# A change to a kernel

A Trainium2 kernel in raw Bass. Each change is traced through the code before it is run; then its result is given, and at the end why.

## The inputs

From the reference program:

~~~python
D_MODEL = 1024
BATCH = 1
SEQ = 512
DEPTH = 1
CHUNK = 128
SGU_HEADS = 8
SGU_HEAD_DIM = D_MODEL // SGU_HEADS
SGU_WIDTH = SGU_HEADS * SGU_HEAD_DIM
POOL_WINDOWS = (2, 4, 8, 16)
POOL_GROUPS = len(POOL_WINDOWS)
POOL_WIDTH = D_MODEL
POOL_GROUP_DIM = POOL_WIDTH // POOL_GROUPS
N_BRANCHES = 2
SPLIT_SGU = 2 * SGU_WIDTH
SPLIT_POOL = SPLIT_SGU + POOL_WIDTH
IN_WIDTH = SPLIT_POOL + N_BRANCHES * D_MODEL
N_EXPERTS = 16
N_EXPERT_GROUPS = 4
EXPERTS_PER_GROUP = N_EXPERTS // N_EXPERT_GROUPS
TOP_K = 2
D_EXPERT = D_MODEL // 2
N_MOD = 6
EPS = 1e-6
kernel_name = 'hybrid_sgu_pool_grouped_moe_adaln'
_drawn_inputs = setup_inputs
def setup_inputs(seed: int = 0) -> dict:
    key = jax.random.key(seed)
    ks = jax.random.split(key, 24)
    f32 = jnp.float32
    nrm = lambda k, shape, s: jax.random.normal(k, shape, f32) * s
    L, D = DEPTH, D_MODEL
    return {
        'x': nrm(ks[0], (BATCH, SEQ, D), 1.0),
        'c': nrm(ks[1], (BATCH, D), 1.0),
        'w_ada': nrm(ks[2], (L, D, N_MOD * D), 0.5 * D ** -0.5),
        'b_ada': nrm(ks[3], (L, N_MOD * D), 0.02),
        'norm_mix_g': 1.0 + nrm(ks[4], (L, D), 0.02),
        'w_in': nrm(ks[5], (L, D, IN_WIDTH), D ** -0.5),
        'v_norm_g': 1.0 + nrm(ks[6], (L, SGU_WIDTH), 0.02),
        'sgu_w': nrm(ks[7], (L, SGU_HEADS, CHUNK, CHUNK), CHUNK ** -0.5),
        'sgu_b': 1.0 + nrm(ks[8], (L, SGU_HEADS, CHUNK), 0.1),
        'pool_w': nrm(ks[9], (L, POOL_GROUPS, POOL_GROUP_DIM, POOL_GROUP_DIM), POOL_GROUP_DIM ** -0.5),
        'pool_scale': 1.0 + nrm(ks[10], (L, POOL_WIDTH), 0.1),
        'w_branch_a': nrm(ks[11], (L, SGU_WIDTH, D), SGU_WIDTH ** -0.5),
        'w_branch_b': nrm(ks[12], (L, POOL_WIDTH, D), POOL_WIDTH ** -0.5),
        'w_out': nrm(ks[13], (L, D, D), D ** -0.5),
        'norm_ffn_g': 1.0 + nrm(ks[14], (L, D), 0.02),
        'router_w': nrm(ks[15], (D, N_EXPERTS), D ** -0.5),
        'router_bias': nrm(ks[16], (N_EXPERTS,), 0.01),
        'w_exp_gate': nrm(ks[17], (L, N_EXPERTS, D, D_EXPERT), D ** -0.5),
        'w_exp_up': nrm(ks[18], (L, N_EXPERTS, D, D_EXPERT), D ** -0.5),
        'w_exp_down': nrm(ks[19], (L, N_EXPERTS, D_EXPERT, D), D_EXPERT ** -0.5),
        'final_norm_g': 1.0 + nrm(ks[20], (D,), 0.02),
    }
def setup_inputs(seed=0):
    import zlib
    import numpy as np
    out = dict(_drawn_inputs(seed))
    spreads = {}
    factors = {'norm_mix_g': 6.159,
     'v_norm_g': 17.753,
     'final_norm_g': 8.116,
     'norm_ffn_g': 8.0,
     'router_bias': 4.248}
    for name, (base, spread) in spreads.items():
        noise = np.random.default_rng([zlib.crc32(name.encode()), seed]).standard_normal(out[name].shape)
        drawn = base * np.exp(spread * noise) if base else spread * noise
        out[name] = jnp.asarray(drawn.astype(out[name].dtype))
    for name, factor in factors.items():
        out[name] = (out[name] * factor).astype(out[name].dtype)
    return out
~~~

## The kernel

This version passes the check below. Parts that the changes do not touch are left out, as marked.

~~~python
from contextlib import ExitStack
import concourse.bass as bass
from concourse import mybir
F32 = mybir.dt.float32
F32R = mybir.dt.float32r
I32 = mybir.dt.int32
ALU = mybir.AluOpType
ACT = mybir.ActivationFunctionType
AX_X = mybir.AxisListType.X
ds = bass.ds
P = 128
SEQ = 512
NT = SEQ // P
D = 1024
ND = D // P
NH = 8
E = 16
# ... lines 18 to 22 left out
CH = 2048
CC = CH // ND
RING_A = 4
RING = 6
# ... lines 27 to 29 left out
RAW_V = RAW_ADA
RAW_G = RAW_V + G0
ADA_PLACE = (0, 1, 2, 3, 5, 6, 8, 9)
V_PLACE = (4, 7, 10, 11)
V_SPLIT = (0, 2, 1, 3)
# ... lines 35 to 43 stand in the diff
    w_a = A["w_branch_a"][0].rearrange("(k p) n -> p k n", p=P)
    w_b = A["w_branch_b"][0].rearrange("(k p) n -> p k n", p=P)
    w_out = A["w_out"][0].rearrange("(k p) n -> p k n", p=P)
    w_gate = A["w_exp_gate"][0].rearrange("e (k p) f -> e p k f", p=P)
    w_up = A["w_exp_up"][0].rearrange("e (k p) f -> e p k f", p=P)
# ... lines 49 to 51 left out
    hf_dram = nc.dram_tensor("hf_rows", (SEQ, D), F32, kind="Internal").ap()
    y_dram = nc.dram_tensor("expert_rows", (2 * SEQ, D), F32, kind="Internal").ap()
    hf_out = hf_dram.rearrange("(t p) d -> p t d", p=P)
    y_pairs = y_dram.rearrange("(t p two) d -> t p (two d)", p=P, two=2)
    ctx = ExitStack()
    with ctx:
        def sb(name, shape, dt=F32):
            return ctx.enter_context(nc.sbuf_tensor(name, shape, dt))
        def sem(name):
            return ctx.enter_context(nc.semaphore(name))
        ps = ctx.enter_context(nc.psum_tensor("ps", [P, 8, 512], F32))
        ident = sb("ident", [P, P])
        ones = sb("ones", [P, P])
        before = sb("before", [P, P])
        signal = sb("signal", [1, RING, E])
        raw = sb("raw", [P, RING, CH])
        wsplit = sb("wsplit", [P, RING, 2, CH], F32R)
        with nc.sbuf_tensor("hT", [P, 2, ND, SEQ], F32R) as hT:
            pass
# ... lines 71 to 77 stand in the diff
        work = sb("work", [P, 5 * D])
        mx = sb("mx", [P, NT * D])
        tmp = sb("tmp", [P, 2 * D])
        iota1 = sb("iota1", [P, P])
        before_r = sb("before_r", [P, P], F32R)
# ... lines 83 to 100 left out
        info = sb("info", [P, NT, E, 4], F32R)
        base = sb("base", [P, TILES_MAX])
        expert_of = sb("expert_of", [P, 32], I32)
        weights_of = sb("weights_of", [P, 2, TILES_MAX], I32)
        row_w = sb("row_w", [P, TILES_MAX])
# ... lines 106 to 113 stand in the diff
        v = raw[:, 4:6, :].rearrange("p s c -> p (s c)")
        macc_a = raw[:, 4, :].rearrange("p (b n) -> p b n", n=512)
        xT_late = raw[:, 5, :].rearrange("p (k n) -> p k n", n=SEQ)
        macc_b = raw[:, 4:6, :].rearrange("p s c -> p (s c)")
        hf = raw[:, 4:6, :].rearrange("p s (t d) -> p (s t) d", d=D)
        shf, gff = raw[:, 0, 0:D], raw[:, 0, D:2 * D]
        ya = wsplit[:, 2:4, :, :].rearrange("p s a (b n) -> p s (a b) n", n=SEQ)
        yb = wsplit[:, 4:6, :, :].rearrange("p s a (b n) -> p s (a b) n", n=SEQ)
# ... lines 122 to 124 left out
        rows_c = raw[0:48, 5, D:D + P]
        gm = tmp[:, 0:D]
        hg = work[:, 0:D]
        y = work[:, D:2 * D]
        act_g = work[:, 2 * D:2 * D + FE]
        a_t = work[:, 2 * D + FE:3 * D]
# ... lines 131 to 139 stand in the diff
        x_in = [sem(f"x_in{t}") for t in range(NT)]
        wnat_in, bsb_in, router_in, bb_in = map(sem, ("wnat_in", "bsb_in", "router_in", "bb_in"))
        bias_in, wpool_in, gff_in, x_again = map(sem, ("bias_in", "wpool_in", "gff_in", "x_again"))
        landed = [sem(f"landed{s}") for s in range(RING)]
        hi_ready, lo_ready, chunk_used, ada_used, ada_step = map(
            sem, ("hi_ready", "lo_ready", "chunk_used", "ada_used", "ada_step"))
        consts, pool_step, causal, cols_t, cols_ready, c_ready = map(
            sem, ("consts", "pool_step", "causal", "cols_t", "cols_ready", "c_ready"))
        maccb_zero, rms_ready, xT_saved = map(sem, ("maccb_zero", "rms_ready", "xT_saved"))
        ws_t, ws_ready, squares, xhat_ready, xT_t, mod_mm, mod_ready, gain_ready = map(
            sem, ("ws_t", "ws_ready", "squares", "xhat_ready", "xT_t", "mod_mm", "mod_ready", "gain_ready"))
        h_aff, h_hi, h_lo = map(sem, ("h_aff", "h_hi", "h_lo"))
        chain, rooted = sem("chain"), sem("rooted")
        v_gelu, v_centred, v_square, v_ready, u_ready = map(
            sem, ("v_gelu", "v_centred", "v_square", "v_ready", "u_ready"))
        s_mm, ya_f, ya_hi, ya_lo = map(sem, ("s_mm", "ya_f", "ya_hi", "ya_lo"))
        z_ready, pooled_ready, mix_mm, yb_hi, yb_lo = map(
            sem, ("z_ready", "pooled_ready", "mix_mm", "yb_hi", "yb_lo"))
        gate_ready, merge_a, merge_t, merge_b, m_hi, m_lo = map(
            sem, ("gate_ready", "merge_a", "merge_t", "merge_b", "m_hi", "m_lo"))
        row_mm, row_ready, o_tile, x2_half = map(sem, ("row_mm", "row_ready", "o_tile", "x2_half"))
        sq2, hf_scaled, hf_ready, hf_saved, hf_t, hfT_ready, logits_mm, expd, mask_ready, pos_mm, tiles_ready = map(
            sem, ("sq2", "hf_scaled", "hf_ready", "hf_saved", "hf_t", "hfT_ready", "logits_mm", "expd", "mask_ready",
                  "pos_mm", "tiles_ready"))
        sel_ready, idx_mm, idx_ready, gathered, hg_t, hg_hi, hg_lo = map(
            sem, ("sel_ready", "idx_mm", "idx_ready", "gathered", "hg_t", "hg_hi", "hg_lo"))
        silu_ready, a_ready, a_trans, aT_hi, aT_lo, y_ready, dest_ready, scattered = map(
            sem, ("silu_ready", "a_ready", "a_trans", "aT_hi", "aT_lo", "y_ready", "dest_ready", "scattered"))
        gfin_in, fin_x, fin_sq, fin_gain, fin_rms_ready, fin_ready, fin_scaled, out_done = map(
# ... lines 169 to 177 stand in the diff
        z0, win_a, win_b = (mx[:, i * (16 + SEQ):(i + 1) * (16 + SEQ)] for i in range(3))
        z = (z0, tmp[:, 0:16 + SEQ])
        pooled = mx[:, 2048:4096].rearrange("p (b k n) -> p b k n", b=2, k=2)
        sig_a = tmp[:, 0:D].rearrange("p (b n) -> p b n", b=2)
# ... lines 182 to 198 left out
        sub_ready = sem("sub_ready")
        def mix_hi(act, activation, i):
            for j in range(2):
                m = 2 * (3 - i) + j
                act.wait_ge(mix_mm, 2 * i + j + 1)
                activation(yb[:, 0, m, :], ps[:, 2 * i + j, :], ACT.Copy,
                           scale=cols[:, 24 + m:25 + m]).then_inc(yb_hi, 1)
        def mix_lo(dve, V, i):
            for j in range(2):
                m = 2 * (3 - i) + j
                dve.wait_ge(yb_hi, 2 * i + j + 1)
                V.scalar_tensor_tensor(out=yb[:, 1, m, :], in0=ps[:, 2 * i + j, :], scalar=cols[:, 24 + m:25 + m],
                                       in1=yb[:, 0, m, :].bitcast(F32), op0=ALU.mult,
                                       op1=ALU.subtract).then_inc(yb_lo, 1)
        def turned(act, activation, t):
            for half in range(2):
# ... lines 215 to 217 left out
                activation(hfT[:, t % 2, 4 * half:4 * half + 4, :].rearrange("p k m -> p (k m)"),
                           ps[:, 5 * (t % 2) + half, :], ACT.Copy).then_inc(hfT_ready, 1)
# ... lines 220 to 232 left out
        def wait_reg(engine, semaphore, value, least=1):
            if not isinstance(value, int):
                value = engine.to_reg(value)
            engine.wait_ge(semaphore, least)
            engine.wait_ge(semaphore, value)
        @block.sync
        def _(sp):
            def load(slot, src, k):
                sp.dma_start(raw[:, slot, :].rearrange("p (k n) -> p k n", k=k), src).then_inc(landed[slot], 16)
# ... lines 242 to 246 left out
            for t in range(NT):
                sp.dma_start(x_tiles[:, t, :], x_rows[:, t, :]).then_inc(x_in[t], 16)
# ... lines 249 to 265 left out
            sp.wait_ge(lo_ready, 1)
# ... lines 267 to 271 left out
            sp.wait_ge(lo_ready, 2)
# ... lines 273 to 279 left out
            for n in range(U0, G0):
                if n < U0 + 2:
                    sp.wait_ge(ada_used, n - U0 + 7)
                else:
                    sp.wait_ge(lo_ready, n - RING_A + 1)
# ... lines 285 to 290 left out
            sp.dma_start(raw[:, 4, :].rearrange("p (a n) -> p a n", n=256),
                         A["pool_w"][0].rearrange("g (k p) n -> p (g k) n", p=P)).then_inc(wpool_in, 16)
            with sp.Fori(0, 4) as q:
                for j, (w, c0) in enumerate(((w_in, 3 * D), (w_a, 0), (w_in, 4 * D), (w_b, 0))):
                    wait_reg(sp, lo_ready, q * 4 + (P0 + 1 + j))
                    wait_reg(sp, ada_used, q * 4 + (5 + j))
                    load(j, w[:, :, ds(q * CC + c0, CC)], ND)
                for j in range(4):
                    wait_reg(sp, lo_ready, q * 4 + (G0 + 1 + j))
                    load(j, w_ada[:, :, ds(q * (4 * CC) + (2 * D + j * CC), CC)], ND)
# ... lines 301 to 306 left out
            sp.wait_ge(lo_ready, O0 + 1)
            sp.dma_start(gff, A["norm_ffn_g"][0].partition_broadcast(P)).then_inc(gff_in, 16)
            for c in range(2):
                sp.wait_ge(lo_ready, M0 - 1 + c)
                load(c + 2, w_gate[0, :, 4 * c:4 * c + 4, :], 4)
            load(1, w_gate[1, :, 4:8, :], 4)
            for c in range(2):
                sp.wait_ge(lo_ready, M0 + 1 + c)
# ... lines 315 to 323 left out
            for c in range(2):
                sp.wait_ge(lo_ready, M0 + 3 + c)
                load(c + 4, w_down[0, :, 2 * c:2 * c + 2, :], 2)
            def part(i, table, chunks, source):
                new = sp.value_load(weights_of[0:1, 0, ds(table, 1)], min_val=0, max_val=1)
                again = sp.value_load(weights_of[0:1, 1, ds(table, 1)], min_val=0, max_val=1)
                with sp.If(new > 0):
                    for c in chunks:
                        wait_reg(sp, lo_ready, i * 6 + (25 + c))
                        src, k = source(c)
                        load(c, src.rearrange("a p k f -> (a p) k f"), k)
                with sp.If(again > 0):
                    for c in chunks:
                        wait_reg(sp, lo_ready, i * 6 + (25 + c))
                        sp.dma_start(signal[:, c, :], A["router_bias"]).then_inc(landed[c], 16)
            sp.wait_ge(tiles_ready, 1)
            tiles = sp.value_load(expert_of[0:1, 31:32], min_val=0, max_val=7) + E
            with sp.Fori(2, tiles) as i:
                e = sp.value_load(expert_of[0:1, ds(i, 1)], min_val=0, max_val=E - 1)
                e_prev = sp.value_load(expert_of[0:1, ds(i - 1, 1)], min_val=0, max_val=E - 1)
                part(i, i, range(4), lambda c: ((w_gate if c < 2 else w_up)[ds(e, 1), :, 4 * (c % 2):4 * (c % 2) + 4, :],
                                                4))
                part(i, i - 1, range(4, RING), lambda c: (w_down[ds(e_prev, 1), :, 2 * (c - 4):2 * (c - 4) + 2, :], 2))
            e = sp.value_load(expert_of[0:1, ds(tiles - 1, 1)], min_val=0, max_val=E - 1)
# ... lines 348 to 358 stand in the diff
            sp.wait_ge(out_done, 16 * NT)
        @block.gpsimd
        def _(pool):
            g = nc.gpsimd
# ... lines 363 to 388 left out
            for h in range(NH):
                pool.wait_ge(ya_hi, h + 1)
                g.tensor_tensor(ya[:, 1, h, :], u[:, h, :], ya[:, 0, h, :].bitcast(F32),
                                ALU.subtract).then_inc(ya_lo, 1)
# ... lines 393 to 396 left out
            def gather(j):
                wait_reg(pool, idx_ready, j + 1)
                wait_reg(pool, hg_t, j, 0)
                g.indirect_dma_start(out=hg, out_offset=None, in_=hf_dram,
                                     in_offset=bass.IndirectOffsetOnAxis(ap=tok_idx[:, 0:1], axis=0),
                                     bounds_check=SEQ - 1, oob_is_err=False).then_inc(gathered, 16)
            def scatter(j):
                wait_reg(pool, y_ready, j + 1)
                wait_reg(pool, dest_ready, j + 1)
                g.indirect_dma_start(out=y_dram, out_offset=bass.IndirectOffsetOnAxis(ap=dest_now[:, 0:1], axis=0),
                                     in_=y, in_offset=None, bounds_check=2 * SEQ - 1,
                                     oob_is_err=False).then_inc(scattered, 16)
            for c in range(2):
                pool.wait_ge(hi_ready, M0 + c + 1)
                pool.wait_ge(lo_ready, M0 + c)
                g.tensor_tensor(wsplit[:, c + 2, 1, :], raw[:, c + 2, :], wsplit[:, c + 2, 0, :].bitcast(F32),
                                ALU.subtract).then_inc(lo_ready, 1)
# ... lines 414 to 419 left out
            g.memset(hg, 0.0).then_inc(hg_zero, 1)
            pool.wait_ge(hg_zero, 1)
            for j in range(4):
                gather(j)
            pool.wait_ge(y_zero, 16 * NT)
# ... lines 425 to 446 stand in the diff
        @block.scalar
        def _(act):
            A_ = nc.scalar.activation
            def hi(n, slot, count, used=None):
                act.wait_ge(landed[slot], count)
                if used is not None:
                    act.wait_ge(chunk_used, used)
                A_(wsplit[:, n, 0, :], raw[:, slot, :], ACT.Copy).then_inc(hi_ready, 1)
# ... lines 455 to 463 left out
            for t in range(NT):
# ... lines 465 to 467 left out
                A_(raw[:, 5, 0:D], x_tiles[:, t, :], ACT.Square, accum_out=stats[:, t:t + 1]).then_inc(squares, 1)
# ... lines 469 to 471 left out
            for t in range(NT):
                A_(x_tiles[:, t, :], x_tiles[:, t, :], ACT.Copy, scale=stats[:, t:t + 1]).then_inc(xhat_ready, 1)
            act.wait_ge(xT_t, NT)
            for b in range(2):
                A_(xT_late[:, 2 * b:2 * b + 2, :], ps[:, 2 * b:2 * b + 2, :], ACT.Copy).then_inc(xT_saved, 1)
# ... lines 477 to 481 left out
            def h_high(k):
                x_k = ps[:, 4 + k, :] if k < 4 else xT_late[:, k - 4, :]
                act.wait_ge(h_aff, k + 1)
                A_(hT[:, 0, k, :], x_k, ACT.Copy).then_inc(h_hi, 1)
# ... lines 486 to 498 left out
            for n in range(V0, G0):
# ... lines 500 to 502 left out
                if n < U0 and n % 2:
                    act.wait_ge(chunk_used, n + 1)
# ... lines 505 to 508 left out
                if n == U0:
                    for t in range(NT):
# ... lines 511 to 513 left out
                        A_(wsplit[:, 2, 0, 0:D], v[:, t * D:(t + 1) * D], ACT.Square,
                           accum_out=stats[:, 20 + t:21 + t]).then_inc(v_square, 1)
                if n == U0 + 1:
                    act.wait_ge(ws_t, 1)
                    act.wait_ge(y_zero, 16 * NT)
                    A_(wsT, ps[:, 6:8, :].rearrange("p b n -> p (b n)"), ACT.Copy).then_inc(ws_ready, 1)
                    act.wait_ge(ws_ready, 1)
                    act.dma_start(bsb, A["sgu_b"][0].rearrange("h i -> (h i)").partition_broadcast(P)).then_inc(bsb_in, 16)
                if U0 <= n < P0:
                    act.wait_ge(chunk_used, n + 1)
# ... lines 524 to 527 left out
                if n == P0:
                    for h in range(NH):
# ... lines 530 to 532 left out
                        A_(ya[:, 0, h, :], u[:, h, :], ACT.Copy).then_inc(ya_hi, 1)
                if n > P0 + 1:
                    mix_hi(act, A_, n - P0 - 2)
                if n >= P0:
                    i = n - P0
                    act.wait_ge(chunk_used, n + 1)
                    act.wait_ge(ya_lo, NH)
                    act.wait_ge(s_mm, NH)
                    for j in range(2):
                        if i:
                            act.wait_ge(pooled_ready, 2 * i + j - 1)
                        A_(z[j][:, 16:], ps[:, 2 * i + j, :], ACT.Copy).then_inc(z_ready, 1)
            mix_hi(act, A_, 2)
            mix_hi(act, A_, 3)
            with act.Fori(0, 4) as q:
                def hi_next(j):
                    act.wait_ge(landed[(j + 1) % 4], (q * 2 + (RAW_G // 4 + 1 + (2 if j == 3 else 0))) * 16)
                    act.wait_ge(chunk_used, q * 4 + (G0 + j))
                    A_(wsplit[:, (j + 1) % 2, 0, :], raw[:, (j + 1) % 4, :], ACT.Copy).then_inc(hi_ready, 1)
                hi_next(0)
                act.wait_ge(chunk_used, q * 4 + (G0 + 1))
# ... lines 554 to 557 left out
                act.wait_ge(chunk_used, q * 4 + (G0 + 3))
# ... lines 559 to 561 left out
            act.wait_ge(chunk_used, G0 + 15)
            for k in range(ND):
                act.wait_ge(merge_b, k + 1)
                A_(hT[:, 0, k, :], merged[:, k, :], ACT.Copy).then_inc(m_hi, 1)
# ... lines 566 to 570 left out
            for t in range(NT):
# ... lines 572 to 575 left out
                A_(hf[:, t, :], x_tiles[:, t, :], ACT.Square, accum_out=stats[:, 24 + t:25 + t]).then_inc(sq2, 1)
# ... lines 577 to 585 left out
            def rows_hi(j):
                act.wait_ge(hg_t, j + 1)
                A_(hgT[:, 0, :, :].rearrange("p k m -> p (k m)"), ps[:, 2:4, :].rearrange("p b n -> p (b n)"),
                   ACT.Copy).then_inc(hg_hi, 1)
            def silu(i, gate_used):
                act.wait_ge(chunk_used, gate_used)
                act.wait_ge(a_ready, i)
                A_(act_g, ps[:, 0, :], ACT.Silu).then_inc(silu_ready, 1)
            def a_hi(i):
                act.wait_ge(a_trans, i + 1)
                A_(aT[:, 0, :, :].rearrange("p k m -> p (k m)"), ps[:, 4, :], ACT.Copy).then_inc(aT_hi, 1)
            def tile(i, gate_used):
                def hi_c(c):
                    act.wait_ge(landed[c], (i + (2, 2, 3, 3, 2, 2)[c] + (13 if c < 4 else 0)) * 16)
                    act.wait_ge(chunk_used, i * 6 + (31 + c))
                    A_(wsplit[:, c, 0, :], raw[:, c, :], ACT.Copy).then_inc(hi_ready, 1)
# ... lines 602 to 614 left out
            tiles = act.value_load(expert_of[0:1, 31:32], min_val=0, max_val=7) + E
            with act.Fori(2, tiles - 1) as i:
                tile(i, i * 6 + 32)
            def last_hi(c):
                act.wait_ge(landed[c], tiles * 16 + 14 * 16)
                act.wait_ge(chunk_used, tiles * 6 + (25 + c))
                A_(wsplit[:, c, 0, :], raw[:, c, :], ACT.Copy).then_inc(hi_ready, 1)
            last_hi(0)
            silu(tiles - 1, tiles * 6 + 26)
# ... lines 624 to 636 stand in the diff
                   accum_out=stats[:, 28 + t:29 + t]).then_inc(fin_sq, 1)
                if t % 2:
                    act.wait_ge(fin_sq, t + 1)
                    A_(root[:, t - 1:t + 1], stats[:, 27 + t:29 + t], ACT.Sqrt, bias=eps_col[:, 0:1],
# ... lines 641 to 645 left out
            A_(x_tiles[:, 2, :], scaled, ACT.Copy, scale=stats[:, 30:31]).then_inc(fin_scaled, 1)
            act.wait_ge(fin_scaled, 1)
            act.dma_start(out_rows[:, 2, :], x_tiles[:, 2, :]).then_inc(out_done, 16)
        @block.vector
        def _(dve):
            V = nc.vector
            steps = [0]
            def step(ins):
                steps[0] += 1
                ins.then_inc(chain, 1)
            def done():
                dve.wait_ge(chain, steps[0])
            def lo(n, slot):
                V.tensor_tensor(wsplit[:, n, 1, :], raw[:, slot, :], wsplit[:, n, 0, :].bitcast(F32),
                                ALU.subtract).then_inc(lo_ready, 1)
# ... lines 661 to 663 left out
            def inv_rms(col, n):
                m, yv, sq = stats[:, col:col + n], nrm[:, 0:n], nrm[:, NT:NT + n]
                yi, mi = nrm[:, 0:n].bitcast(I32), m.bitcast(I32)
                step(V.tensor_scalar(m, m, 1.0 / D, EPS, ALU.mult, ALU.add))
                done()
                step(V.tensor_scalar(yi, mi, 1, None, ALU.logical_shift_right))
# ... lines 670 to 702 left out
            def ada(acc, slot, a):
                for k in range(ND):
                    ins = V.scalar_tensor_tensor(out=acc, in0=raw[:, slot, k * CC:(k + 1) * CC],
# ... lines 706 to 743 left out
            def h_low(k):
                dve.wait_ge(h_hi, k + 1)
                V.tensor_tensor(hT[:, 1, k, :], ps[:, 4 + k, :] if k < 4 else xT_late[:, k - 4, :],
                                hT[:, 0, k, :].bitcast(F32), ALU.subtract).then_inc(h_lo, 1)
# ... lines 748 to 766 left out
            for n in range(V0, G0):
                if n >= U0 - 1:
                    lo_n(n + 1, (RAW_V + n + 1) % RING_A)
                if n == U0:
# ... lines 771 to 775 left out
                    for t in range(NT):
                        V.tensor_scalar(v[:, t * D:(t + 1) * D], v[:, t * D:(t + 1) * D], stats[:, 16 + t:17 + t],
                                        None, ALU.subtract).then_inc(v_centred, 1)
# ... lines 779 to 798 left out
                if n >= P0:
# ... lines 800 to 803 left out
                    for j in range(2):
# ... lines 805 to 820 left out
                        V.tensor_tensor(out_j[:, 0:w - 1], src[:, 16:16 + w - 1], z[j][:, 16:16 + w - 1],
                                        ALU.subtract).then_inc(pooled_ready, 1)
# ... lines 823 to 829 left out
            def merged_lo(k):
                dve.wait_ge(m_hi, k + 1)
                V.tensor_tensor(hT[:, 1, k, :], merged[:, k, :], hT[:, 0, k, :].bitcast(F32),
                                ALU.subtract).then_inc(m_lo, 1)
            def gate_round(q, last=False):
# ... lines 835 to 843 left out
                dve.wait_ge(chunk_used, q * 4 + (G0 + 2))
# ... lines 845 to 856 left out
                dve.wait_ge(chunk_used, q * 4 + (G0 + 4))
# ... lines 858 to 870 left out
            dve.wait_ge(lo_ready, O0 + 1)
# ... lines 872 to 901 left out
            def mixed(t, half):
                if t < NT - 1:
                    dve.wait_ge(o_tile, 2 * t + half + 1)
                else:
                    dve.wait_ge(chunk_used, M0 - 1 + half)
# ... lines 907 to 933 left out
            V.tensor_tensor(r_d3, lg, r_4.unsqueeze(2).broadcast_to(te), ALU.subtract).then_inc(sub_ready, 1)
# ... lines 935 to 997 left out
            def indices(j):
                dve.wait_ge(idx_mm, j + 1)
                dve.wait_ge(gathered, j * 16)
# ... lines 1001 to 1004 left out
            def rows_lo(j):
                dve.wait_ge(hg_hi, j + 1)
                V.tensor_tensor(hgT[:, 1, :, :].rearrange("p k m -> p (k m)"),
                                ps[:, 2:4, :].rearrange("p b n -> p (b n)"),
                                hgT[:, 0, :, :].rearrange("p k m -> p (k m)").bitcast(F32),
                                ALU.subtract).then_inc(hg_lo, 1)
# ... lines 1011 to 1047 left out
            step(V.tensor_tensor(r_i, r_i, r_first, ALU.subtract))
# ... lines 1049 to 1058 left out
            def hidden(i, up_used):
                dve.wait_ge(silu_ready, i + 1)
                dve.wait_ge(chunk_used, up_used)
                dve.wait_ge(a_trans, i)
                V.tensor_tensor(a_t, ps[:, 1, :], act_g, ALU.mult).then_inc(a_ready, 1)
            def a_lo(i):
                dve.wait_ge(aT_hi, i + 1)
                V.tensor_tensor(aT[:, 1, :, :].rearrange("p k m -> p (k m)"), ps[:, 4, :],
                                aT[:, 0, :, :].rearrange("p k m -> p (k m)").bitcast(F32),
                                ALU.subtract).then_inc(aT_lo, 1)
            def destination(j):
                dve.wait_ge(idx_ready, j + 1)
                dve.wait_ge(scattered, j * 16)
                V.tensor_copy(dest_now[:, :], row_dest[:, ds(j, 1)]).then_inc(dest_ready, 1)
            def results(j, used):
                dve.wait_ge(chunk_used, used)
                dve.wait_ge(idx_ready, j + 1)
                dve.wait_ge(scattered, j * 16)
                V.scalar_tensor_tensor(out=y, in0=ps[:, 5:7, :].rearrange("p b n -> p (b n)"),
                                       scalar=row_w[:, ds(j, 1)], in1=gf, op0=ALU.mult,
                                       op1=ALU.mult).then_inc(y_ready, 1)
# ... lines 1080 to 1097 left out
                    results(i - 1, down_used)
            def expert_ahead(i):
                return dve.value_load(expert_of[0:1, ds(i + 2, 1)], min_val=0, max_val=E - 1)
            tile(0, expert_ahead(0), M0 + 4, False)
            tile(1, expert_ahead(1), 6 + 34, True, 6 + 36)
# ... lines 1103 to 1114 stand in the diff
            ins.then_inc(tail_sel_ready, 1)
            dve.wait_ge(hi_ready, tiles * 6 + 31)
            lo(0, 0)
            hidden(tiles - 1, tiles * 6 + 28)
            dve.wait_ge(hi_ready, tiles * 6 + 32)
            lo(1, 1)
            dve.wait_ge(aT_hi, tiles)
# ... lines 1122 to 1155 stand in the diff
                dve.wait_ge(rooted, NT + 2 * count)
                step(V.reciprocal(z, root[:, col - 28:col - 26]))
                step(V.reciprocal(z2, root[:, col - 28:col - 26]))
                done()
# ... lines 1160 to 1163 left out
                done()
                V.scalar_tensor_tensor(out=m, in0=q, scalar=1.5, in1=z2, op0=ALU.add,
                                       op1=ALU.mult).then_inc(fin_rms_ready, 1)
                dve.wait_ge(fin_rms_ready, count)
# ... lines 1168 to 1177 stand in the diff
        def _(pe):
            def three(out, w_hi, w_lo, m_hi_, m_lo_, first, last):
                nc.tensor.matmul(out, w_hi, m_hi_, start=first, stop=False)
                nc.tensor.matmul(out, w_hi, m_lo_, start=False, stop=False)
# ... lines 1182 to 1194 left out
            for t in range(NT):
                pe.wait_ge(xhat_ready, t + 1)
                for k in range(ND):
                    mm = nc.tensor.transpose(ps[:, (k + 4) % ND, t * P:(t + 1) * P], x_tiles[:, t, k * P:(k + 1) * P],
# ... lines 1199 to 1202 left out
            def wblock(s, part, k, width):
                return wsplit[:, s, part, k * width:(k + 1) * width]
            def v_chunk(n, tokens, used):
                s, half, kh = split_slot(n), n % 2, n // 2
                pe.wait_ge(lo_ready, n + 1)
# ... lines 1208 to 1215 left out
                if used:
                    mm.then_inc(chunk_used, 1)
            def by_feature(s, moving, bank):
                for m in range(2):
                    for k in range(ND):
                        col = k * CC + m * P
                        w_hi, w_lo = wsplit[:, s, 0, col:col + P], wsplit[:, s, 1, col:col + P]
                        mm = three(ps[:, bank + m, :], w_hi, w_lo, moving[:, 0, k, :], moving[:, 1, k, :],
                                   k == 0, k == ND - 1)
                mm.then_inc(chunk_used, 1)
# ... lines 1226 to 1233 left out
            for n in range(U0, P0):
                pe.wait_ge(lo_ready, n + 1)
# ... lines 1236 to 1267 left out
            for n in range(P0, G0):
                pe.wait_ge(lo_ready, n + 1)
# ... lines 1270 to 1276 left out
            with pe.Fori(0, 4) as q:
                for j in range(4):
                    pe.wait_ge(lo_ready, q * 4 + (G0 + j + 1))
# ... lines 1280 to 1295 left out
            pe.wait_ge(lo_ready, O0 + 1)
# ... lines 1297 to 1304 left out
            mm.then_inc(chunk_used, 1)
            pe.wait_ge(lo_ready, O0 + 2)
# ... lines 1307 to 1309 left out
            mm.then_inc(chunk_used, 1)
            pe.wait_ge(lo_ready, O0 + 3)
            pe.wait_ge(m_lo, ND)
            for t in range(NT):
                mm = out_tile(O0 + 2, t)
                mm.then_inc(o_tile if t < NT - 1 else chunk_used, 1)
                if t == 0:
                    pe.wait_ge(lo_ready, O0 + 4)
                mm = out_tile(O0 + 3, t)
                mm.then_inc(o_tile if t < NT - 1 else chunk_used, 1)
# ... lines 1320 to 1359 left out
            def turn(j):
                pe.wait_ge(gathered, j * 16 + 16)
                pe.wait_ge(hg_lo, j)
                for k in range(ND):
                    mm = nc.tensor.transpose(ps[:, 2 + k // 4, (k % 4) * P:(k % 4 + 1) * P],
                                             hg[:, k * P:(k + 1) * P], ident[:, :])
                mm.then_inc(hg_t, 1)
            def gate_up(i, first_chunk, slot0):
                pe.wait_ge(hg_lo, i + 1)
                for c in range(4):
                    pe.wait_ge(lo_ready, first_chunk + (c + 1))
# ... lines 1371 to 1374 left out
                    mm.then_inc(chunk_used, 1)
            def down(i, first_chunk, slot0=4, bank=5, between=None):
                pe.wait_ge(aT_lo, i + 1)
                if bank == 5:
                    pe.wait_ge(y_ready, i)
                for c in range(2):
                    pe.wait_ge(lo_ready, first_chunk + (c + 1))
# ... lines 1382 to 1387 left out
                    mm.then_inc(chunk_used, 1)
# ... lines 1389 to 1396 left out
            def expert_ahead(i):
                return pe.value_load(expert_of[0:1, ds(i + 2, 1)], min_val=0, max_val=E - 1)
# ... lines 1399 to 1413 left out
            tiles = pe.value_load(expert_of[0:1, 31:32], min_val=0, max_val=7) + E
            with pe.Fori(2, tiles - 1) as i:
                tile(i, expert_ahead(i))
            gate_up(tiles - 1, tiles * 6 + 24, 0)
            down(tiles - 2, tiles * 6 + 28, between=lambda: turn_hidden(tiles - 1))
            pe.wait_ge(aT_lo, tiles)
            pe.wait_ge(lo_ready, tiles * 6 + 32)
            for half in range(2):
                for w in range(half, 4, 2):
                    for c in range(2):
                        k = 2 * c + w // 2
                        mm = three(ps[:, LAST_BANK + half, :], aT_last[:, 0, k, :], aT_last[:, 1, k, :],
                                   wblock(c, 0, w, 512), wblock(c, 1, w, 512), k == 0, k == NF - 1)
                mm.then_inc(chunk_used, 1)
            def tail_add(j, t, half, first, last):
                for part in range(2):
                    mm = nc.tensor.matmul(pair[t][:, half, :], tail_sel[:, j, t * P:(t + 1) * P],
                                          (y_hi, y_lo)[part][j][:, half * 512:half * 512 + 512],
# ... lines 1432 to 1447 stand in the diff
def kernel(**inputs):
    import numpy as _np
    import concourse.bacc as _bacc
    from concourse import mybir as _mybir
# ... lines 1452 to 1458 left out
    out = nc.dram_tensor("out_0", (1, SEQ, D), F32, kind="ExternalOutput").ap()
# ... lines 1460 to 1462 left out
~~~

## The check

Each version is built for the chip and then run in the instruction-level simulator with its race detector on. The run must end, and the outputs must be finite and agree with the reference within bounds. A version can fail by a data race, a semaphore race, a deadlock, NaN or inf, wrong values, a read of memory that it has not written, or a refusal by the build. The simulator fills memory that was never written with NaN and refuses most reads of bytes that still belong to an earlier tile. The race detector takes semaphore waits and drains, with what follows from them, as order. Queue order serves between TensorE's matmuls and transposes, except in the row-tile case below; on another engine it does not order a compute instruction's write after an earlier compute instruction's read, whatever the distance. It also counts as data races, when nothing orders them, two engines on one PSUM bank and 32-partition quadrant, reads included; two matmuls from different row tiles of one tiling mode into one bank and quadrant; and two Pool instructions in which different Q7 cores both read or both write the same 16 partitions, the cores being counted from each operand's start partition. A wait on an engine's compute instruction covers its earlier compute instructions. Most reads of SBUF or PSUM bytes last written under another tensor's name are refused, padding included.

## Change 1, to the kernel above

~~~diff
--- before.py
+++ after.py
@@ -35,9 +35,10 @@
 RAW_O = RAW_G + 32
 TILES_MAX = E + 8
 LAST_BANK = 2
+TAIL = 3
 SKIP = 2048
 LEAST = 1.1754943508222875e-38
-FIN_X = (4, 5, 6, 8)
+FIN_X = (2, 4, 6, 8)
 def tokens_moe_kernel(nc, A, out):
     w_ada = A["w_ada"][0].rearrange("(k p) n -> p k n", p=P)
     w_in = A["w_in"][0].rearrange("(k p) n -> p k n", p=P)
@@ -71,7 +72,7 @@
         hgT = sb("hgT", [P, 2, ND, P], F32R)
         aT = sb("aT", [P, 2, NF, P], F32R)
         aT_last = hgT[:, :, 0:NF, :]
-        with nc.sbuf_tensor("below_tail", [P, 3 * D], F32), nc.sbuf_tensor("tail_sel", [P, 2, SEQ], F32R) as tail_sel:
+        with nc.sbuf_tensor("below_tail", [P, 3 * D], F32), nc.sbuf_tensor("tail_sel", [P, TAIL, SEQ], F32R) as tail_sel:
             pass
         with nc.sbuf_tensor("below_sel", [P, 3 * D], F32), nc.sbuf_tensor("sel", [P, NT, P], F32R) as sel:
             pass
@@ -106,8 +107,8 @@
         row_dest = sb("row_dest", [P, TILES_MAX], I32)
         tok_idx = sb("tok_idx", [P, 1], I32)
         dest_now = sb("dest_now", [P, 1], I32)
-        tail_idx = sb("tail_idx", [P, 2], I32)
-        tail_tok = sb("tail_tok", [P, 2])
+        tail_idx = sb("tail_idx", [P, TAIL], I32)
+        tail_tok = sb("tail_tok", [P, TAIL])
         iota_i = sb("iota_i", [P, P], I32)
         tok_i = sb("tok_i", [P, NT], I32)
         tok_f = sb("tok_f", [P, NT])
@@ -131,9 +132,9 @@
         gf = tmp[:, D:2 * D]
         hfT = work[:, 0:2 * D].rearrange("p (b k m) -> p b k m", b=2, m=P)
         rt = work[:, 3 * D + NT * P:5 * D]
-        gfin = work[:, 4 * D:5 * D]
-        y_hi = [wsplit[:, 2 + j, 0, 0:D] for j in range(2)]
-        y_lo = [wsplit[:, 2 + j, 1, 0:D] for j in range(2)]
+        gfin = hg
+        y_hi = [wsplit[:, 2 + j // 2, 0, j % 2 * D:(j % 2 + 1) * D] for j in range(TAIL)]
+        y_lo = [wsplit[:, 2 + j // 2, 1, j % 2 * D:(j % 2 + 1) * D] for j in range(TAIL)]
         pair = [ps[:, 0:2, :], ps[:, 4:6, :], ps[:, 6:8, :], ps[:, 2:4, :]]
         scaled = raw[:, 2, D:2 * D]
         rows_in = sem("rows_in")
@@ -169,9 +170,7 @@
             sem, ("gfin_in", "fin_x", "fin_sq", "fin_gain", "fin_rms_ready", "fin_ready", "fin_scaled", "out_done"))
         y_zero, zero_row, hg_zero, tail_sel_ready, tail_hi, tail_lo, tail_mm = map(
             sem, ("y_zero", "zero_row", "hg_zero", "tail_sel_ready", "tail_hi", "tail_lo", "tail_mm"))
-        pair_in = [sem(f"pair_in{t}") for t in range(2)]
-        y_in = [sem(f"y_in{t}") for t in range(2, NT)]
-        y_sum, y_added = sem("y_sum"), sem("y_added")
+        y_in = [sem(f"y_in{t}") for t in range(NT)]
         x_tiles = mx[:, :].rearrange("p (t d) -> p t d", t=NT)
         u = mx[:, :].rearrange("p (m n) -> p m n", n=SEQ)
         merged = u
@@ -348,11 +347,8 @@
             for c in range(2):
                 wait_reg(sp, lo_ready, tiles * 6 + (25 + c))
                 load(c, w_down[ds(e, 1), :, 2 * c:2 * c + 2, :].rearrange("a p k f -> (a p) k f"), 2)
+            wait_reg(sp, gathered, tiles * 16 + 16)
             sp.dma_start(gfin, A["final_norm_g"].partition_broadcast(P)).then_inc(gfin_in, 16)
-            wait_reg(sp, scattered, tiles * 16 - 32)
-            wait_reg(sp, lo_ready, tiles * 6 + 30)
-            for t in range(2):
-                sp.dma_start(raw[:, t + 2, :], y_pairs[t]).then_inc(pair_in[t], 16)
             for i, t in enumerate((0, 1, 3)):
                 sp.wait_ge(fin_ready, i + 1)
                 sp.dma_start(out_rows[:, t, :], x_tiles[:, t, :]).then_inc(out_done, 16)
@@ -425,22 +421,17 @@
             scatter(0)
             pool.wait_ge(tiles_ready, 1)
             tiles = pool.value_load(expert_of[0:1, 31:32], min_val=0, max_val=7) + E
-            with pool.Fori(2, tiles - 1) as i:
+            with pool.Fori(2, tiles - 2) as i:
                 gather(i + 2)
                 scatter(i - 1)
+            gather(tiles)
             wait_reg(pool, gathered, tiles * 16 + 16)
-            wait_reg(pool, scattered, tiles * 16 - 32)
-            for t in range(2, NT):
-                pool.dma_start(x_tiles[:, t, :], y_pairs[t][:, 0:D], accum_op=ALU.add).then_inc(y_in[t - 2], 16)
-            for t in range(2):
-                pool.wait_ge(pair_in[t], 16)
-                g.tensor_tensor(raw[:, t + 2, 0:D], raw[:, t + 2, 0:D], raw[:, t + 2, D:2 * D],
-                                ALU.add).then_inc(y_sum, 1)
+            wait_reg(pool, scattered, tiles * 16 - 48)
+            for t in range(NT):
+                pool.dma_start(x_tiles[:, t, :], y_pairs[t][:, 0:D], accum_op=ALU.add).then_inc(y_in[t], 16)
+            for t in range(NT):
                 pool.wait_ge(y_in[t], 16)
-                pool.dma_start(x_tiles[:, t + 2, :], y_pairs[t + 2][:, D:2 * D],
-                               accum_op=ALU.add).then_inc(y_in[t], 16)
-                pool.wait_ge(y_sum, t + 1)
-                g.tensor_tensor(x_tiles[:, t, :], x_tiles[:, t, :], raw[:, t + 2, 0:D], ALU.add).then_inc(y_added, 1)
+                pool.dma_start(x_tiles[:, t, :], y_pairs[t][:, D:2 * D], accum_op=ALU.add).then_inc(y_in[t], 16)
             pool.wait_ge(gfin_in, 16)
             pool.wait_ge(fin_x, FIN_X[2])
             g.tensor_tensor(scaled, x_tiles[:, 2, :], gfin, ALU.mult).then_inc(fin_gain, 1)
@@ -624,13 +615,15 @@
             last_hi(1)
             act.wait_ge(a_trans, tiles)
             A_(aT_last[:, 0, :, :].rearrange("p k m -> p (k m)"), ps[:, 4, :], ACT.Copy).then_inc(aT_hi, 1)
+            act.wait_ge(y_ready, tiles - 2)
+            act.wait_ge(chunk_used, tiles * 6 + 28)
+            A_(y_hi[0], y, ACT.Copy).then_inc(tail_hi, 1)
             root_table(2)
             act.wait_ge(y_ready, tiles - 1)
-            act.wait_ge(chunk_used, tiles * 6 + 28)
-            A_(y_hi[0].rearrange("p (b n) -> p b n", b=2), ps[:, 5:7, :], ACT.Copy).then_inc(tail_hi, 1)
+            A_(y_hi[1].rearrange("p (b n) -> p b n", b=2), ps[:, 5:7, :], ACT.Copy).then_inc(tail_hi, 1)
             for half in range(2):
                 act.wait_ge(y_ready, tiles + half)
-                A_(y_hi[1][:, half * 512:half * 512 + 512], ps[:, LAST_BANK + half, :], ACT.Copy).then_inc(tail_hi, 1)
+                A_(y_hi[2][:, half * 512:half * 512 + 512], ps[:, LAST_BANK + half, :], ACT.Copy).then_inc(tail_hi, 1)
             for t in range(NT):
                 act.wait_ge(fin_x, FIN_X[t])
                 A_(raw[:, 4 + t % 2, D:2 * D] if t < 2 else raw[:, t % 2, D:2 * D], x_tiles[:, t, :], ACT.Square,
@@ -1103,12 +1096,13 @@
             tiles = dve.value_load(expert_of[0:1, 31:32], min_val=0, max_val=7) + E
             with dve.Fori(2, tiles - 1) as i:
                 tile(i, expert_ahead(i), i * 6 + 34, True, i * 6 + 36)
-            step(V.tensor_scalar(tail_idx[:, :], row_dest[:, ds(tiles - 2, 2)], 1, None, ALU.logical_shift_right))
+            step(V.tensor_scalar(tail_idx[:, :], row_dest[:, ds(tiles - 3, TAIL)], 1, None,
+                                 ALU.logical_shift_right))
             done()
             step(V.tensor_copy(tail_tok[:, :], tail_idx[:, :]))
             done()
             dve.wait_ge(idx_mm, tiles + 1)
-            for j in range(2):
+            for j in range(TAIL):
                 for t in range(NT):
                     ins = V.tensor_scalar(tail_sel[:, j, t * P:(t + 1) * P], iota1[:, :], float(t * P - 1),
                                           tail_tok[:, j:j + 1], ALU.add, ALU.is_equal)
@@ -1122,34 +1116,28 @@
             V.tensor_tensor(aT_last[:, 1, :, :].rearrange("p k m -> p (k m)"), ps[:, 4, :],
                             aT_last[:, 0, :, :].rearrange("p k m -> p (k m)").bitcast(F32),
                             ALU.subtract).then_inc(aT_lo, 1)
+            dve.wait_ge(tail_hi, 1)
+            V.tensor_tensor(y_lo[0], y, y_hi[0].bitcast(F32), ALU.subtract).then_inc(tail_lo, 1)
             dve.wait_ge(chunk_used, tiles * 6 + 30)
             y_53 = ps[:, 5:7, :].rearrange("p b n -> p (b n)")
             V.scalar_tensor_tensor(out=y_53, in0=y_53, scalar=row_w[:, ds(tiles - 2, 1)], in1=gf, op0=ALU.mult,
                                    op1=ALU.mult).then_inc(y_ready, 1)
-            dve.wait_ge(tail_hi, 1)
-            V.tensor_tensor(y_lo[0], y_53, y_hi[0].bitcast(F32), ALU.subtract).then_inc(tail_lo, 1)
+            dve.wait_ge(tail_hi, 2)
+            V.tensor_tensor(y_lo[1], y_53, y_hi[1].bitcast(F32), ALU.subtract).then_inc(tail_lo, 1)
             for half in range(2):
                 c = slice(half * 512, half * 512 + 512)
                 dve.wait_ge(chunk_used, tiles * 6 + (31 + half))
                 V.scalar_tensor_tensor(out=ps[:, LAST_BANK + half, :], in0=ps[:, LAST_BANK + half, :],
                                        scalar=row_w[:, ds(tiles - 1, 1)], in1=gf[:, c], op0=ALU.mult,
                                        op1=ALU.mult).then_inc(y_ready, 1)
-                dve.wait_ge(tail_hi, half + 2)
-                V.tensor_tensor(y_lo[1][:, c], ps[:, LAST_BANK + half, :], y_hi[1][:, c].bitcast(F32),
+                dve.wait_ge(tail_hi, half + 3)
+                V.tensor_tensor(y_lo[2][:, c], ps[:, LAST_BANK + half, :], y_hi[2][:, c].bitcast(F32),
                                 ALU.subtract).then_inc(tail_lo, 1)
             def final_sum(t, half, count):
                 dve.wait_ge(tail_mm, count)
-                if t < 2:
-                    dve.wait_ge(y_added, t + 1)
-                else:
-                    dve.wait_ge(y_in[t - 2], 32)
+                dve.wait_ge(y_in[t], 32)
                 x_h = x_tiles[:, t, half * 512:half * 512 + 512]
                 V.tensor_tensor(x_h, pair[t][:, half, :], x_h, ALU.add).then_inc(fin_x, 1)
-            for half in range(2):
-                for t in range(NT - 1):
-                    final_sum(t, half, 3 * half + t + 1)
-            for half in range(2):
-                final_sum(NT - 1, half, 7 + half)
             def final_root(col, count):
                 m, half = stats[:, col:col + 2], fin_half[:, col - 28:col - 26]
                 z, z2, q = ps[:, 0, 0:2], nrm[:, col - 28:col - 26], ps[:, 0, 4:6]
@@ -1168,10 +1156,17 @@
             def final_scale(t):
                 V.scalar_tensor_tensor(out=x_tiles[:, t, :], in0=x_tiles[:, t, :], scalar=stats[:, 28 + t:29 + t],
                                        in1=gfin, op0=ALU.mult, op1=ALU.mult).then_inc(fin_ready, 1)
+            for t in range(2):
+                for half in range(2):
+                    final_sum(t, half, 2 * t + half + 1)
             dve.wait_ge(gfin_in, 16)
             final_root(28, 1)
             final_scale(0)
+            for half in range(2):
+                final_sum(2, half, 5 + half)
             final_scale(1)
+            for half in range(2):
+                final_sum(3, half, 7 + half)
             final_root(30, 2)
             final_scale(3)
         @block.tensor
@@ -1432,16 +1427,21 @@
                                           start=first and part == 0, stop=last and part == 1)
                 return mm
             pe.wait_ge(tail_sel_ready, 1)
-            pe.wait_ge(tail_lo, 1)
+            pe.wait_ge(tail_lo, 2)
             pe.wait_ge(idx_ready, tiles + 1)
-            for half in range(2):
-                for t in range(NT - 1):
-                    tail_add(0, t, half, True, False)
-                    pe.wait_ge(tail_lo, half + 2)
-                    tail_add(1, t, half, False, True).then_inc(tail_mm, 1)
-            for half in range(2):
-                tail_add(0, NT - 1, half, True, False)
-                tail_add(1, NT - 1, half, False, True).then_inc(tail_mm, 1)
+            for t in range(2):
+                for half in range(2):
+                    for j in range(2):
+                        tail_add(j, t, half, j == 0, False)
+            for t in range(2):
+                for half in range(2):
+                    pe.wait_ge(tail_lo, half + 3)
+                    tail_add(2, t, half, False, True).then_inc(tail_mm, 1)
+            for t in range(2, NT):
+                for half in range(2):
+                    for j in range(TAIL):
+                        mm = tail_add(j, t, half, j == 0, j == TAIL - 1)
+                    mm.then_inc(tail_mm, 1)
 _INS = ["x", "c", "w_ada", "b_ada", "norm_mix_g", "w_in", "v_norm_g", "sgu_w", "sgu_b", "pool_w", "pool_scale",
         "w_branch_a", "w_branch_b", "w_out", "norm_ffn_g", "router_w", "router_bias",
         "w_exp_gate", "w_exp_up", "w_exp_down", "final_norm_g"]
~~~

### Trace

1. Hunks in order.
 - Constants: `TAIL = 3`, `FIN_X = (2, 4, 6, 8)`.
 - `tail_sel` becomes [P, 3, 512]. `tail_idx` and `tail_tok` become 3 wide.
 - `gfin` moves from `work[4D:5D]` to `hg`. `y_hi`/`y_lo` get three entries in `wsplit` slots 2 and 3.
 - Semaphores `pair_in`, `y_sum`, `y_added` go; `y_in` has four.
 - SP: `gfin` load waits on `gathered`; the pair loads go.
 - Pool: one scatter fewer, `gather(tiles)` peeled, eight accumulating DMAs.
 - ACT: `y_hi[0]` copied from `y` before `root_table(2)`; later entries shift.
 - DVE: three selections, a new `y_lo[0]`, final sums reordered.
 - PE: tail sums regrouped by token tile.

2. Placement of `tail_sel`. It starts 3D floats (12288 bytes) above the point where `work` is allocated, since both scoped tensors end before `work`. It now covers `work` floats 3D to 4D+512, ending at 18432 bytes of the 20480 that `work` has. Old `gfin` at 4D..5D would collide, and it has moved. Does anything else live at 4D..4D+512? `rt` does, for routing. The old version already overwrote 4D..5D with the `gfin` DMA and 3D..4D with `tail_sel`, so no `rt` value there was needed this late. The DVE write follows `done()` and `idx_mm >= tiles + 1`, well after routing. PE reads the bytes as `tail_sel`, the name they were written under.

3. Scatter count. Pool runs `scatter(0)`, then `Fori(2, tiles - 2)` with `scatter(i - 1)`, so 1..tiles-4. For tiles = 16 that is 0..12, 13 scatters, 208 = 16*16-48. The new wait is exactly that value. Gathers: 0..3, then 4..tiles-1, then `gather(tiles)`: 17 gathers, 272 = `tiles * 16 + 16`. Counts agree.

4. Does any DVE wait still need the removed scatter? The DVE loop's last trip is i = tiles-2, and `results(i - 1, ...)` gives j = tiles-3, waiting `scattered >= (tiles-3)*16` = 208, which is met. `destination(j)` is called in lines left out. It waits for scatter j-1, which needs `y_ready >= j`, that is `results(j-1)`. `results(i - 1)` is the last line printed of `tile(i)`, just before `def expert_ahead`. A `destination(i)` ahead of it in tile i could never have finished in the passing kernel, so j is at most i-1. The largest is tiles-3, with the same met wait. No deadlock arises here.

5. `y_ready` numbers. Loop results 0..tiles-3 leave tiles-2. ACT's new `act.wait_ge(y_ready, tiles - 2)` is met before the DVE tail. The `y_53` update makes tiles-1, and the two halves make tiles and tiles+1. All ACT waits match, and `down(tiles - 2)` needs only tiles-2.

6. Cycle check between ACT and DVE. ACT gives `aT_hi`, then needs `chunk_used >= tiles*6+28`. PE posts that at the end of `gate_up(tiles-1)`. DVE's `hidden(tiles - 1, tiles * 6 + 28)` already depended on it. DVE then waits `tail_hi >= 1`, which ACT gives without further DVE work. `aT_lo` comes earlier, so PE proceeds. Moving `root_table(2)` after the copy adds no circular wait in the printed lines; its body is left out.

7. `y_hi` storage. CH = 2048 = 2D, so entries 0 and 1 are the halves of slot 2 and entry 2 is the first half of slot 3. `gate_up(tiles-1)` last reads slots 2 and 3, and `chunk_used` tiles*6+28 covers it. The last down projection reads `wblock(c, ...)` for c = 0, 1 only. DVE's `y_lo[0]` follows `tail_hi`, which follows that wait. These bytes are free.

8. Contents of `y`. `results(tiles-3)` writes it after scatter tiles-4 is complete; nobody writes it later. ACT reads after `y_ready`, DVE after `tail_hi >= 1`. The skipped scatter leaves those `y_dram` rows zero after `y_zero`, and the selection matmul adds them. `row_dest[:, ds(tiles - 3, TAIL)]` names tiles tiles-3..tiles-1, matching `y_hi[0..2]`. SKIP = 2048 shifted right by one is 1024, outside tokens 0..511.

9. `gfin` in `hg`: can a transpose still read it? `gather(tiles)` waits `hg_t >= tiles`, so turns 0..tiles-1 have finished before the gather that SP waits for. Would a `turn(tiles)` exist? The PE tile body is left out. After the loop `gate_up(tiles - 1)` needs `hg_lo >= tiles`, or turn tiles-1. Pool's own wait for the last `gathered` suggests no consumer of that gather. The DMA increment is waited in full, and the Trainium skill's DMA page says the full count means all data landed. So gather and load are ordered.

10. Removed waits. `pair_in` and SP's `lo_ready` wait guarded raw slots 2 and 3. What now orders Pool's write of `scaled` in raw slot 2? `fin_x >= 6` follows `tail_mm`, which follows PE's use of that slot's split chunk, hence its `lo_ready` and the raw reads before it. That closes the gap.

11. Accumulating DMAs. Each tile's first is issued after `scattered` and `gathered`; the second after `y_in[t] >= 16`; DVE waits 32. The skill's DMA page warns that two accumulates on the same bytes need such a wait, and it is there. Tiles 0 and 1 now follow the path tiles 2 and 3 used.

12. PE groups. Each `pair[t][:, half, :]` is one bank: t=0 banks 0, 1; t=1 banks 4, 5; t=2 banks 6, 7; t=3 banks 2, 3. One `start` opens each bank's group, so interleaving across banks does not clear another group. `tail_lo >= 2` follows ACT and DVE reads of `y_53` in banks 5, 6; bank 4's `aT_lo` read and bank 0/1's `hidden` read are earlier DVE work. Banks 2, 3 are written only after `tail_lo >= 4`, when both halves were read.

13. Final order. `tail_mm` for (t, half) is 2t+half+1: 1..4, 5, 6, 7, 8. DVE uses the same numbers, and `fin_x` after each tile is 2, 4, 6, 8. `final_root(28, 1)` needs `rooted` NT+2, which ACT posts after `fin_x >= 4`, already reached. Its scratch is in bank 0, where PE no longer writes, and the earlier DVE reads of bank 0 are ordered through `rooted`. `final_scale(1)` before `final_sum(3)` blocks nothing. `final_root(30, 2)` follows eight sums.

14. Weighing. No printed line gives a fault. The riskiest new access is the `gfin` DMA into `hg`, closed by `wait_reg(sp, gathered, tiles * 16 + 16)` together with `gather`'s `hg_t` wait; the residual risk is in the left-out PE tile body. The forecast is that the version should pass.

Verdict before the run: it passes the check (chance of passing: 82 in 100).

### Result

The version passed the check. It also gave the right result on a Trainium2 chip.

## Why change 1 passed

A near version failed with a data race:

~~~text
RaceCondition: Single-core race (core 0)
WRITE(tail_sel) without proper synchronization with prior op WRITE(work) that updates gfin_in to 16, but this WRITE only waited on gfin_in >= 0. The prior op is SDMA packets on HWDGE queue of SP (qSPDynamicHW) engines 0,1,2,3,4,5,6,7,8,9,10,11,12,13,14,15 (#179 on engine 0).
Prior Instruction I-474 :  SP DMACopy out=[dt.float32@work_set+4096:[[5120, 128], [1, 1024]]] in=[dt.float32@in_final_norm_g_set:[[0, 128], [1, 1024]]] queue=qSPDynamicHW mode=Copy oob_is_err=True cce_op=AluOpType.bypass single_packet=False ant_dge_precooked=True  update:S[gfin_in]+=16
[cut]
~~~

From that version to this one:

~~~diff
--- before.py
+++ after.py
@@ -133,5 +133,5 @@
         hfT = work[:, 0:2 * D].rearrange("p (b k m) -> p b k m", b=2, m=P)
         rt = work[:, 3 * D + NT * P:5 * D]
-        gfin = work[:, 4 * D:5 * D]
+        gfin = hg
         y_hi = [wsplit[:, 2 + j // 2, 0, j % 2 * D:(j % 2 + 1) * D] for j in range(TAIL)]
         y_lo = [wsplit[:, 2 + j // 2, 1, j % 2 * D:(j % 2 + 1) * D] for j in range(TAIL)]
@@ -348,4 +348,5 @@
                 wait_reg(sp, lo_ready, tiles * 6 + (25 + c))
                 load(c, w_down[ds(e, 1), :, 2 * c:2 * c + 2, :].rearrange("a p k f -> (a p) k f"), 2)
+            wait_reg(sp, gathered, tiles * 16 + 16)
             sp.dma_start(gfin, A["final_norm_g"].partition_broadcast(P)).then_inc(gfin_in, 16)
             for i, t in enumerate((0, 1, 3)):
~~~

`TAIL = 3` is what could most easily have broken the kernel. `tail_sel` sits above `below_tail` (3*D floats) and, at 3*512 floats, covers `work` floats 3072 to 4607. At two entries it ended at 4095, just below the old `gfin = work[:, 4 * D:5 * D]`.

The near version kept that `gfin`. Its message names both accesses: SP's DMA into `work_set+4096` over 1024 floats, and the DVE write of `tail_sel`, which `only waited on gfin_in >= 0`. They share floats 4096 to 4607, and DVE waits on `gfin_in` only later, before `final_root(28, 1)`. The rule that decides it comes from the message and the check: except between TensorE's matmuls and transposes, two writes to the same bytes need a wait or a drain, or what follows from them, between them.

This version puts `gfin` in `hg`, floats 0 to 1023, away from `tail_sel`. `hg` has its own earlier users, so SP first runs `wait_reg(sp, gathered, tiles * 16 + 16)`. Seventeen gathers at `tiles` = 16 make 272, so every gather has landed. The last one waited for `hg_t` of `tiles`, so turns 0 to `tiles - 1` have read `hg`. The new place without the new wait was not run.

The trace in hindsight. The forecast was right. Step 2 decided it: it placed `tail_sel` at 3D to 4D+512 and noted "Old `gfin` at 4D..5D would collide, and it has moved". The near version's message names that very pair. Step 9 supplied the other half, the wait that makes `hg` free. One detail of step 12 is wrong: `hidden` reads only bank 1 (`ps[:, 1, :]`), and bank 0 is read by ACT in `silu`. `hidden` waits for that through `silu_ready`, so the order holds. Recounted: 13 scatters give 208, 17 gathers give 272, `y_ready` reaches `tiles - 2` before the tail, and `tail_mm` runs 1 to 8.

Steps 4, 6 and 9 leaned partly on left-out lines: where `destination` is called, the body of `root_table`, and whether a further turn reads `hg`. The pass settles these for the simulator, and the separate chip run gave the right result.

To carry over. When a tensor that is laid over another by scoped allocation grows, recompute its end in the lower tensor's floats and check every view there, DMA targets included; if a view is moved, check that its load waits for the last users of the new place.
